# A change to a kernel

A Trainium2 kernel in raw Bass. Each change is traced through the code before it is run; then its result is given, and at the end why.

## The inputs

From the reference program:

~~~python
D_MODEL = 2048
BATCH = 1
SEQ = 256
DEPTH = 2
W_CONV = D_MODEL // 2
HEAD_DIM = 64
N_Q_HEADS = (D_MODEL // 2) // HEAD_DIM
N_KV_HEADS = N_Q_HEADS // 4
GQA_GROUP = N_Q_HEADS // N_KV_HEADS
W_ATT = N_Q_HEADS * HEAD_DIM
W_KV = N_KV_HEADS * HEAD_DIM
W_MIX = W_CONV + W_ATT
IN_SPLITS = [W_CONV, W_CONV, W_CONV, W_ATT, W_KV, W_KV, W_ATT]
W_IN = sum(IN_SPLITS)
CONV_WIDTH = 31
CONV_PAD = CONV_WIDTH // 2
WINDOW = 128
BLK = 128
NUM_BUCKETS = 32
MAX_DISTANCE = 128
PLE_DIM = 256
EPS = 1e-6
NEG = -1e30
DEPTH_2 = 1
D_MIX = D_MODEL
RWKV_HEAD = 64
RWKV_WIDTH = D_MIX // 2
RWKV_HEADS = RWKV_WIDTH // RWKV_HEAD
DECAY_LORA = 64
AAA_LORA = 64
GATE_LORA = 160
GN_EPS = 64e-5
QK_NOPE = 128
QK_ROPE = 64
V_HEAD = 128
MLA_WIDTH = D_MIX - RWKV_WIDTH
MLA_HEADS = MLA_WIDTH // V_HEAD
Q_LORA = 512
KV_LORA = 512
ROPE_THETA = 10000.0
Q_BLOCK = 128
D_FF = 5632
CONV_W = 3
NORM_EPS = 1e-6
NEG_INF = -1e30
D_IN = sum(IN_SPLITS_2)
_drawn_inputs = setup_inputs
def setup_inputs(seed=0):
    out = dict(first_inputs(seed))
    for name, value in second_inputs(seed + 1).items():
        if name != "x":
            out[name + "_2"] = value
    return out
def setup_inputs(seed=0):
    import zlib
    import numpy as np
    out = dict(_drawn_inputs(seed))
    spreads = {}
    factors = {'norm_g': 4.811,
     'conv_b': 3.686,
     'cln_g': 6.134,
     'cln_b': 7.198,
     'sink': 8.0,
     'pe_g': 3.612,
     'rwkv_w2_2': 32.399,
     'rwkv_k_k_2': 15.575,
     'rwkv_gn_w_2': 11.149,
     'rwkv_gn_b_2': 31.183,
     'mla_q_norm_g_2': 8.0,
     'mla_kv_norm_g_2': 5.586,
     'ffn_conv_b_2': 19.193,
     'rwkv_k_a_2': 3.38,
     'ffn_norm_g_2': 5.172}
    for name, (base, spread) in spreads.items():
        noise = np.random.default_rng([zlib.crc32(name.encode()), seed]).standard_normal(out[name].shape)
        drawn = base * np.exp(spread * noise) if base else spread * noise
        out[name] = jnp.asarray(drawn.astype(out[name].dtype))
    for name, factor in factors.items():
        out[name] = (out[name] * factor).astype(out[name].dtype)
    return out
~~~

## The kernel

This version passes the check below. Parts that the changes do not touch are left out, as marked.

~~~python
import numpy as np
from contextlib import ExitStack
import concourse.bass as bass
from concourse import mybir
F32 = mybir.dt.float32
F32R = mybir.dt.float32r
I32 = mybir.dt.int32
ALU = mybir.AluOpType
ACT = mybir.ActivationFunctionType
AX = mybir.AxisListType
P = 128
D = 2048
T = 256
KB = D // P
# ... lines 15 to 20 left out
UNIT = 2048
# ... lines 22 to 24 left out
RING, LEAD = 4, 2
MLA_H, NOPE, ROPE, VH = 8, 128, 64, 128
FF_KB = 5632 // P
FF_CHUNKS = (32, 12)
# ... lines 29 to 37 left out
UNITS = []
# ... lines 39 to 45 left out
NU = len(UNITS)
COLS = {}
def _cols():
    at = 0
# ... lines 50 to 60 left out
class Sig:
    def __init__(self, ctx, nc, name):
        self.sem = ctx.enter_context(nc.semaphore(name))
        self.base = 0
    def __call__(self, n):
        return self.sem, self.base + n
    def passed(self, n):
        self.base += n
    def ahead(self, n):
        now = Sig.__new__(Sig)
        now.sem, now.base = self.sem, self.base
        self.base += n
        return now
# ... lines 74 to 86 left out
class Chain:
    def __init__(self, sig):
        self.sig, self.n, self.i, self.per, self.eng = sig, 0, 0, 0, None
# ... lines 90 to 95 left out
    def __call__(self, ins):
        ins.then_inc(self.sig.sem, 1)
        self.n += 1
        self.eng.wait_ge(self.sig.sem, self.sig.base + self.n + self.i * self.per)
# ... lines 100 to 106 left out
def program(nc, xT, pT, weights, params, sinks, rel_bias, lora, positions, consts, onehot, band_mask, masks, inv_freq, table, chunk_mats, out):
    ctx = ExitStack()
    with ctx:
        word = 0
        def place(name, shape, dtype=F32, at=None):
            nonlocal word
            n = int(np.prod(shape[1:]))
            n = (n + 7) // 8 * 8
            if at is None:
                at, word = word, word + n
            assert 4 * (at + n) <= room, (name, at + n, room // 4)
            return nc.alloc_sbuf_tensor_at(name, list(shape), dtype, offset=base + 4 * at)
        base = (nc.sbuf_base + 31) // 32 * 32
# ... lines 120 to 123 left out
        whi = place("whi", [P, RING, UNIT], F32R)
# ... lines 125 to 131 left out
        rs = place("rs", [P, T])
        ssq = place("ssq", [P, T])
        sq = place("sq", [P, T])
        t0 = place("t0", [P, T + 8])
        t1 = place("t1", [P, T + 8])
        t2 = place("t2", [P, T + 8])
        t3 = place("t3", [P, T + 8])
        msk = place("msk", [P, 4, P])
        eye2 = place("eye2", [P, DH])
        small = place("small", [P, 8])
        st = place("st", [P, 3, 32])
        area = word
# ... lines 144 to 146 left out
        ps = ctx.enter_context(nc.psum_tensor("ps", [P, 8, 512], F32))
# ... lines 148 to 150 left out
        def sig(name):
            return Sig(ctx, nc, name)
        loaded = sig("loaded")
        raw_in = [sig(f"raw_in{r}") for r in range(RING)]
        hi_done, lo_done, mm_done, ev_done = sig("hi_done"), sig("lo_done"), sig("mm_done"), sig("ev_done")
        dve_chain, act_chain, pool_chain = Chain(sig("dve_step")), Chain(sig("act_step")), Chain(sig("pool_step"))
        h_new, hi_new, sq_done = sig("h_new"), sig("hi_new"), sig("sq_done")
        stat_in, stat_mm, stat_ms, stat_rt, rs_done = (sig(n) for n in ("stat_in", "stat_mm", "stat_ms", "stat_rt", "rs_done"))
        stored = sig("stored")
        def load_unit(sp, u, x=None):
            r = u % RING
            sp.dma_start(raw[:, r, :], weights[u if x is None else x, :, :]).then_inc(raw_in[r].sem, 16)
        def spread(x, n, at=1):
            dims = [list(d) for d in x.ap]
            return bass.AP(tensor=x.tensor, offset=x.offset, ap=dims[:at] + [[0, n]] + dims[at:])
        def wlo(s, a=0, b=UNIT):
            return low[:, s, a:b]
        def sp_unit(sp, u0, j, i=0):
            sp.wait_ge(mm_done.sem, 4 * i + (u0 + j + 1))
            load_unit(sp, u0 + j + RING, None if isinstance(i, int) and i == 0 else 4 * i + (u0 + j + RING))
        def act_split(act, u0, j, i=0):
            v = u0 + j + LEAD
            act.wait_ge(raw_in[v % RING].sem, 16 * i + 16 * (v // RING + 1))
            act.activation(whi[:, v % RING, :], raw[:, v % RING, :], ACT.Copy).then_inc(hi_done.sem, 1)
        def dve_split(v_, u0, j, i=0, width=UNIT):
            v = u0 + j + LEAD
            v_.wait_ge(hi_done.sem, 4 * i + (v + 1))
            v_.tensor_tensor(wlo(v % RING, 0, width), raw[:, v % RING, 0:width], whi[:, v % RING, 0:width].bitcast(F32),
                             ALU.subtract).then_inc(lo_done.sem, 1)
        def pool_split(pool, u0, j, i=0):
            v = u0 + j + LEAD
            pool.wait_ge(hi_done.sem, 4 * i + (v + 1))
            pool.tensor_tensor(wlo(v % RING), raw[:, v % RING, :], whi[:, v % RING, :].bitcast(F32),
                               ALU.subtract).then_inc(lo_done.sem, 1)
        def products(pe, u, dst, w0, op, k, start, stop):
            s = u % RING
# ... lines 187 to 193 stand in the diff
                pe.wait_ge(ev_done.sem, 4 * i + (u + 2 - need))
            b = u % 2 if bank is None else bank
# ... lines 196 to 202 stand in the diff
                body(m, 0, m)
            turns = (n - head) // 4
            done = head
            if turns > 1:
                with eng.Fori(0, turns) as i:
                    if chain:
                        chain.loop(i, per)
                    for j in range(4):
                        body(head + j, i, head + j)
                if chain:
                    chain.looped(turns)
                done += 4 * turns
            for m in range(done, n):
                body(m, 0, m)
        def together(*stages):
# ... lines 218 to 238 left out
        par_in = sig("par_in")
        x_in = [sig(f"x_in{q}") for q in range(4)]
        table_mm, table_sb, table_out = sig("table_mm"), sig("table_sb"), sig("table_out")
        sq_in = sig("sq_in")
        sqs = [place(f"sqs{x}", [P, KB, T], at=area + x * KB * 2 * T) for x in range(2)]
# ... lines 244 to 246 left out
        tb = place("tb", [HEADS, 512], at=area + KB * T)
# ... lines 248 to 255 left out
        x_lo = sig("x_lo")
        def prologue():
# ... lines 258 to 272 left out
            def _(act):
                def high(q):
                    act.wait_ge(*x_in[q](16))
                    for k in range(4 * q, 4 * q + 4):
                        act.activation(opnd[1][:, k, 0:T], hT[:, k, :], ACT.Copy, scale=par_of("norm_g", 0)[:, k:k + 1]).then_inc(hi_new.sem, 1)
                def split(v):
                    act.wait_ge(raw_in[v].sem, 16)
                    act.activation(whi[:, v, :], raw[:, v, :], ACT.Copy).then_inc(hi_done.sem, 1)
# ... lines 281 to 287 left out
                for q in range(4):
                    act.activation(quarters(sqs[0], q), quarters(hT, q), ACT.Square).then_inc(sq_in.sem, 1)
            @block.vector
            def _(v):
                v.memset(small[:, 0:1], 0.0).then_inc(ev_done.sem, 2)
                g = par_of("norm_g", 0)
                def split(u):
                    v.wait_ge(hi_done.sem, u + 1)
                    v.tensor_tensor(wlo(u), raw[:, u, :], whi[:, u, :].bitcast(F32), ALU.subtract).then_inc(lo_done.sem, 1)
# ... lines 297 to 306 left out
            def _(pool):
                pool.memset(small[:, 2:3], 0.0).then_inc(sq_done.sem, 1)
# ... lines 309 to 316 left out
        def stat_pe(pe, stat, bank=7):
            pe.matmul(ps[:, bank, 0:T], ones[:, :], ssq[:, :], start=True, stop=True).then_inc(stat[0].sem, 1)
        def stat_dve(v, stat, bank=7):
            v.wait_ge(*stat[0](1))
            v.tensor_scalar(sq[:, :], ps[:, bank, 0:T], 1.0 / D, EPS, ALU.mult, ALU.add).then_inc(stat[1].sem, 1)
            v.wait_ge(*stat[2](1))
            v.reciprocal(rs[:, :], sq[:, :]).then_inc(stat[3].sem, 1)
            v.wait_ge(*stat[3](1))
        def stat_act(act, stat):
            act.wait_ge(*stat[1](1))
            act.activation(sq[:, :], sq[:, :], ACT.Sqrt).then_inc(stat[2].sem, 1)
# ... lines 328 to 346 left out
        def ln_v(v, m, op, ln):
# ... lines 348 to 350 left out
            if m == 2:
                v.wait_ge(*ln[0](1))
                v.tensor_scalar(t0[:, 0:T], ps[:, 2, 0:T], -1.0 / (CB * P), None, ALU.mult).then_inc(ln[1].sem, 1)
                v.wait_ge(*ln[1](3))
                v.tensor_tensor(y_ln[:, :, :], y_ln[:, :, :], spread(t0[:, 0:T], CB), ALU.add).then_inc(ln[1].sem, 1)
            if m == 4:
# ... lines 357 to 359 left out
                v.reciprocal(t1[:, 0:T], t2[:, 0:T]).then_inc(ln[1].sem, 1)
# ... lines 361 to 372 left out
        def ln_a(act, m, op, l, ln):
            g, b = par_of("cln_g", l), par_of("cln_b", l)
            if m == 0:
                act.wait_ge(*ln[1](1))
                act.activation(sq8, az, ACT.Tanh, scale=0.5).then_inc(ln[2].sem, 1)
            if m == 3:
                act.wait_ge(*ln[1](4))
                act.activation(sq8, y_ln[:, :, :], ACT.Square).then_inc(ln[2].sem, 1)
            if m == 4:
                act.wait_ge(*ln[1](5))
                act.activation(t2[:, 0:T], t1[:, 0:T], ACT.Sqrt).then_inc(ln[2].sem, 1)
            if m == 5:
                act.wait_ge(*ln[1](7))
                for c in range(CB):
                    act.activation(y_ln[:, c, :], y_ln[:, c, :], ACT.Identity, scale=g[:, c:c + 1], bias=b[:, c:c + 1]).then_inc(ln[2].sem, 1)
                act.wait_ge(*ln[2](3 + CB))
                act.wait_ge(*ln[0](2))
                act.activation(sq8, y_ln[:, :, :], ACT.Tanh, scale=0.5).then_inc(ln[2].sem, 1)
            if m == 6:
                act.wait_ge(*table_out(16 * HEADS))
                act.wait_ge(*ln[1](9))
                act.activation(op[:, 0:CB, 0:T], y_ln[:, :, :], ACT.Copy).then_inc(ln[2].sem, 1)
        def phase_in(l, u0, op, nxt, ready=None, summed=None):
            conv_w = par_of("conv_w", l).rearrange("p (c k) -> p c k", k=TAPS + 1)
            stat, tanh = stat_here(), tanh_out.ahead(8)
# ... lines 398 to 412 left out
            def _(act):
                def glu(j, i, m):
# ... lines 415 to 417 left out
                    if j % 2:
                        act.wait_ge(ev_done.sem, 4 * i + (u0 + j + 3))
                        act.activation(t2[:, 0:T], t1[:, 0:T], ACT.Tanh, scale=0.5).then_inc(tanh.sem, 1)
# ... lines 421 to 426 left out
            def _(v):
# ... lines 428 to 433 left out
                def conv(part, cc):
                    y = ps[:, 4 + cc % 2, 0:T]
                    k0 = sum(taps_in_part[:part])
# ... lines 437 to 445 left out
                for m in range(44):
                    u = u0 + m
                    v.wait_ge(mm_done.sem, u + 1)
                    if m >= 16:
                        v.tensor_tensor(U[:, m - 16, :], ps[:, u % 2, 0:T], rs[:, :], ALU.mult).then_inc(ev_done.sem, 1)
                    elif m % 2 == 0:
                        v.scalar_tensor_tensor(val, ps[:, u % 2, 0:T], 0.5, rs[:, :], ALU.mult, ALU.mult).then_inc(ev_done.sem, 1)
                    else:
                        v.tensor_tensor(t1[:, 0:T], ps[:, u % 2, 0:T], rs[:, :], ALU.mult).then_inc(ev_done.sem, 1)
                    if 4 <= m < 36:
                        conv(m % 4, m // 4 - 1)
                    if m < 16 and m % 2:
                        v.wait_ge(*tanh(m // 2 + 1))
                        link(v.scalar_tensor_tensor(a_in[:, m // 2, PAD:PAD + T], t2[:, 0:T], 1.0, val, ALU.add, ALU.mult))
                    if m == 35:
                        v.memset(small[:, 4:5], 0.0).then_inc(ln[1].sem, 1)
# ... lines 462 to 465 left out
            def _(pe):
                if l == 0:
                    pe.wait_ge(*x_lo(KB))
                def body(j, i, m):
                    first = isinstance(i, int) and m == 0
# ... lines 471 to 473 left out
                    elif first:
                        pe.wait_ge(*summed(KB))
# ... lines 476 to 481 left out
            def _(pool):
                pool.wait_ge(lo_done.sem, u0 + LEAD)
# ... lines 484 to 498 left out
        def phase_attention(l, op):
# ... lines 500 to 506 left out
            with nc.Block() as block:
# ... lines 508 to 517 left out
                def _(act):
# ... lines 519 to 524 left out
                    for j in range(KV_HEADS):
                        for e in range(2):
                            act.activation(keysT[DH * e:DH * e + DH, j, :], k[DH * (j % 2):DH * (j % 2) + DH, j // 2, :], ACT.Copy).then_inc(att["keys"].sem, 1)
                    act.activation(gate_t, bz, ACT.Tanh, scale=0.5).then_inc(att["gate"].sem, 1)
                    act.wait_ge(*p_loaded(16))
                    act.activation(p_hl[:, :, 0:T], p_in[:, :, :], ACT.Copy).then_inc(p_hi.sem, 1)
                    exps(0)
                    for n in range(pairs + 2):
                        if n + 1 < pairs:
                            exps(n + 1)
                        if n < pairs:
# ... lines 536 to 539 left out
                            act.activation(probsT[:, n % 2, :, :], ps[:, b:b + 2, :], ACT.Copy).then_inc(att["probsT_read"].sem, 1)
                        if n >= 2:
                            act.wait_ge(*att["mixed"](n - 1))
                            act.activation(op[:, CB + n - 2, 0:T], mixed_t[n % 2][:, 0:T], ACT.Copy).then_inc(att["hi"].sem, 1)
                @block.vector
                def _(v):
# ... lines 546 to 549 left out
                    v.scalar_tensor_tensor(bz, gate_t, 1.0, bz, ALU.add, ALU.mult).then_inc(att["gated"].sem, 1)
                    v.wait_ge(*att["gated"](1))
# ... lines 552 to 658 left out
        sq2 = place("sq2", [P, 2, T], at=arena + 39 * T)
# ... lines 660 to 662 left out
        def phase_pe(l, u0):
            p_hl = p_hls[1 - l % 2]
            got, half, squared, summed = e_got.ahead(KB), e_half.ahead(KB), sq_new.ahead(KB), e_sum.ahead(1)
            stage = Stage()
            @stage.sync
            def _(sp):
                units(sp, u0, 2, lambda j, i, m: sp_unit(sp, u0, j, i))
            @stage.scalar
            def _(act):
                for n in range(KB):
                    act.wait_ge(*half(n + 1))
                    act.activation(e_sq[:, n, :], e_raw[:, n, :], ACT.Square, scale=2.0).then_inc(squared.sem, 1)
# ... lines 675 to 677 left out
            def _(v):
                v.wait_ge(lo_done.sem, u0 + LEAD)
# ... lines 680 to 684 left out
                v.memset(small[:, 1:2], 0.0).then_inc(ev_done.sem, 2)
            @stage.gpsimd
            def _(pool):
                link = pool_chain.start(pool)
                link(pool.memset(ssq[:, :], 0.0))
                for n in range(KB):
                    pool.wait_ge(*squared(n + 1))
                    link(pool.tensor_tensor(ssq[:, :], ssq[:, :], e_sq[:, n, :], ALU.add))
                pool.memset(small[:, 2:3], 0.0).then_inc(summed.sem, 1)
                link.end()
            @stage.tensor
            def _(pe):
                for n in range(KB):
                    u = u0 + n // 8
                    if n % 8 == 0:
                        pe.wait_ge(lo_done.sem, u + 1)
                    if n >= 4:
                        pe.wait_ge(*half(n - 3))
                    for k in range(PE_KB):
                        mm = products(pe, u, ps[:, 2 + n % 4, 0:T], (n % 8 * PE_KB + k) * P, p_hl, k, k == 0, k == PE_KB - 1)
                    mm.then_inc(got.sem, 1)
                    if n % 8 == 7:
                        pe.matmul(ps[:, 6, 0:1], ones[:, :], ones[:, 0:1], start=True, stop=True).then_inc(mm_done.sem, 1)
            return stage, summed
        def residual_step(v, link, c, add, nxt, gain, new, written, summed):
            if summed is not None:
                v.wait_ge(summed.sem, summed.base + c)
            v.tensor_tensor(t3[:, 0:T], hT[:, c, :], add, ALU.add).then_inc(new.sem, 1)
            v.wait_ge(new.sem, new.base + c + 1)
            if nxt is not None and gain is not None:
                link(v.tensor_scalar(nxt[:, c, 0:T], t3[:, 0:T], gain[:, c, :], None, ALU.mult))
                v.scalar_tensor_tensor(nxt[:, c, T:2 * T], t3[:, 0:T], gain[:, c, :], nxt[:, c, 0:T].bitcast(F32), ALU.mult, ALU.subtract).then_inc(written.sem, 1)
            elif nxt is not None:
                link(v.tensor_scalar(nxt[:, c, 0:T], t3[:, 0:T], 1.0, None, ALU.mult))
                v.tensor_tensor(nxt[:, c, T:2 * T], t3[:, 0:T], nxt[:, c, 0:T].bitcast(F32), ALU.subtract).then_inc(written.sem, 1)
            if nxt is None and gain is not None:
                link(v.tensor_scalar(hT[:, c, :], t3[:, 0:T], gain[:, c, :], None, ALU.mult))
# ... lines 722 to 728 stand in the diff
                stat = stat_here()
            if gain is not None:
                gain = gain.rearrange("p (c o) -> p c o", o=1)
            second_gain = par_of("final_g").rearrange("p (c o) -> p c o", o=1)
            last4 = u0 + n_units == NU
            new = h_new.ahead(KB)
# ... lines 735 to 740 stand in the diff
            def _(sp):
                units(sp, u0, n_units - 4 * last4, lambda j, i, m: sp_unit(sp, u0, j, i))
            @stage.scalar
            def _(act):
# ... lines 745 to 773 stand in the diff
                if squares == 2:
                    link(v.tensor_tensor(in2_gain[:, :], par_of("final_g"), par_of("attn_g"), ALU.mult))
                def body(j, i, m):
                    u = u0 + j
                    if not isinstance(i, int) or u0 + m + LEAD < NU:
                        dve_split(v, u0, j, i)
                    if (j + 1) % per_block == 0:
                        c = i * (4 // per_block) + j // per_block if not isinstance(i, int) else m // per_block
                        if e_gain is not None and j >= 8:
                            for x in range(2):
                                e = e_raw[:, i * 8 + (2 * j - 16 + x), :] if not isinstance(i, int) else e_raw[:, 2 * m - 16 + x, :]
                                g = e_gain[:, i * 8 + (2 * j - 16 + x), :] if not isinstance(i, int) else e_gain[:, 2 * m - 16 + x, :]
                                v.scalar_tensor_tensor(e, e, g, rs[:, :], ALU.mult, ALU.mult)
                        if gated:
# ... lines 788 to 798 stand in the diff
                    units(v, u0 + 8, 8, lambda j, i, m: body(j + 8, i, m + 8), link, steps * 4)
                else:
                    units(v, u0, n_units - 4 * last4, body, link, steps * 4 // per_block)
                    if last4:
                        for m in range(n_units - 4, n_units):
                            body(m, 0, m)
                link.end()
            @stage.gpsimd
            def _(pool):
                if not squares:
                    return
                link = pool_chain.start(pool)
                total, part = (ssq2[:, :, :], sq2[:, :, :]) if squares == 2 else (ssq[:, :], sq[:, :])
                pool.wait_ge(*new(1))
                link(pool.memset(total, 0.0))
                def body(c, i):
                    pool.wait_ge(squared.sem, squared.base + c + 1)
                    pool.tensor_tensor(total, total, part, ALU.add).then_inc(summed.sem, 1)
                    pool.wait_ge(summed.sem, summed.base + c + 1)
                with pool.Fori(0, KB) as i:
                    body(i, i)
                link.end()
            @stage.tensor
            def _(pe):
                def body(j, i, m):
                    half = j % per_block
# ... lines 825 to 831 stand in the diff
                    stat_pe(pe, stat)
                    units(pe, u0 + 8, 8, lambda j, i, m: body(j + 8, i, m + 8))
                else:
                    units(pe, u0, n_units, body, head=head)
            return stage
        second = area + 2 * KB * T
        uS = place("uS", [P, IN2_UNITS, T], at=arena)
        r_, k_, v_ = uS[:, 0:8, :], uS[:, 8:16, :], uS[:, 16:24, :]
        wa, g0, g1 = uS[:, 24, :], uS[:, 25, :], uS[:, 26, :]
        kpe = uS[64:128, 26, :]
        latent = uS[:, SHIFTED:IN2_UNITS, :]
        slot_block = [24, 25, 26] + [x + n for n in range(RW_B) for x in (8, 0, 16)] + list(range(SHIFTED, IN2_UNITS))
        a_gate = place("a_gate", [P, RW_B, T], at=area)
        kk = place("kk", [P, RW_B, T], at=area + 8 * T)
        bonus = place("bonus", [P, RW_B, T], at=area + 16 * T)
        inst = place("inst", [P, CH * CH], at=area + 24 * T)
        sol = place("sol", [P, CH, CH], at=area + 28 * T)
        lower = place("lower", [P, 32, P], at=area + 24 * T)
# ... lines 850 to 867 left out
        k_mix = place("k_mix", [P, 2, T], at=area + 24 * T)
# ... lines 869 to 875 left out
        ang = sq
        rs1 = place("rs1", [P, T], at=area + 23 * T)
        decay, cs, k_sq, k_inv, rk = t1, t2, t3, ssq, sq
        mx = {n: sig("mix_" + n) for n in ("lora_in", "mask_in", "prev", "got", "wa", "g", "lora_mm", "lora_t", "sqr", "cs", "exps", "sums", "top", "ln",
                                          "inv", "rk", "ready", "low_mm", "low_got", "low_out", "inst_in", "inst_ps", "solved", "sol_out", "cleared",
                                          "sol_in", "lat_sq", "lat_mm", "lat_ms", "lat_rt", "lat_rs", "lat_n", "lat_hi", "lat_lo",
                                          "ms1", "rt1", "rope_in", "causal_in", "angle", "sincos", "swap", "k_rope", "padded")}
        blk_mm, blk_ev = sig("blk_mm"), sig("blk_ev")
# ... lines 884 to 891 left out
        def phase_mix(u0, op, ready, summed):
# ... lines 893 to 924 left out
            def _(act):
                def lora_read(n):
# ... lines 927 to 932 left out
                    act.activation(a_gate[:, n, :], ps[:, 7, 0:T], ACT.Tanh, scale=0.5, bias=cols[:, 8 + n:9 + n]).then_inc(mx["lora_t"].sem, 1)
                    act.wait_ge(*mx["lora_t"](n + 1))
                    act.activation(k_mix[:, n % 2, :], a_gate[:, n, :], ACT.Identity, scale=cols[:, 16 + n:17 + n], bias=cols[:, 24 + n:25 + n])
                def key_square(n):
# ... lines 937 to 939 left out
                    act.activation(k_sq[:, 0:T], k_[:, n, :], ACT.Square, scale=par_of("k_k")[:, n:n + 1]).then_inc(mx["sqr"].sem, 1)
                def decays(n):
                    act.wait_ge(*mx["cs"](n + 1))
                    if n:
                        act.wait_ge(*mx["ready"](n))
                    act.activation(e_pos[:, :, 1:CH + 1], cs[:, 0:T].rearrange("p (c t) -> p c t", t=CH), ACT.Exp)
                    act.activation(e_neg[:, :], cs[:, 0:T], ACT.Exp, scale=-1.0).then_inc(mx["exps"].sem, 1)
                def key_scale(n):
# ... lines 948 to 950 left out
                    act.activation(k_inv[:, :], k_inv[:, :], ACT.Exp, scale=-0.5).then_inc(mx["inv"].sem, 1)
# ... lines 952 to 954 left out
                def highs(x):
                    for c in range(4):
                        act.wait_ge(*mx["lat_n"](4 * x + c + 1))
                        act.activation((c_kv, c_q)[x][:, c, 0:T], latent[:, 4 * x + c, :], ACT.Copy).then_inc(mx["lat_hi"].sem, 1)
                def evict_block(m, b):
                    n = sum(up_blocks[:m]) + b
                    act.wait_ge(*blk_mm(n + 1))
                    bank = 2 + n % 3
# ... lines 963 to 967 left out
                    act.activation(dst, src, ACT.Copy).then_inc(blk_ev.sem, 1)
# ... lines 969 to 975 left out
                def swap_halves(a):
# ... lines 977 to 979 left out
                    act.activation(swapped[32 * a:32 * a + 32, 0:4, :], qT[o:o + 32, 8:12, :], ACT.Copy).then_inc(mx["swap"].sem, 1)
                for j in range(IN2_UNITS):
# ... lines 982 to 997 left out
                    if j == SHIFTED:
                        act.activation(g0, g0, ACT.Tanh, scale=0.5)
                        act.activation(g1[0:32, :], g1[0:32, :], ACT.Tanh, scale=0.5).then_inc(mx["g"].sem, 1)
                    if j == 31:
                        act.wait_ge(ev_done.sem, u0 + 30 + 3)
                        act.wait_ge(*mx["ready"](RW_B))
                        act.activation(sqm_kv[:, :, :], latent[:, 0:4, :], ACT.Square).then_inc(mx["lat_sq"].sem, 1)
# ... lines 1005 to 1014 left out
                act.wait_ge(mm_done.sem, last + 1)
                act.wait_ge(ev_done.sem, last + 3)
                act.activation(sqm_q[:, :, :], latent[:, 4:8, :], ACT.Square).then_inc(mx["lat_sq"].sem, 1)
# ... lines 1018 to 1025 left out
                act.activation(cosT[:, :], ang[:, :], ACT.Sin, scale=0.5).then_inc(mx["sincos"].sem, 1)
# ... lines 1027 to 1031 left out
                act.wait_ge(mm_done.sem, last + 5)
# ... lines 1033 to 1050 left out
            def _(pool):
                pool.wait_ge(lo_done.sem, last + 4)
# ... lines 1053 to 1061 left out
            def _(v):
# ... lines 1063 to 1069 left out
                v.tensor_scalar(cols[:, 0:8], par_of("w0"), 0.5, None, ALU.mult)
# ... lines 1071 to 1074 left out
                def both_roots():
                    v.wait_ge(*stat[0](1))
                    link(v.tensor_scalar(sq[:, :], ps[:, 7, 0:T], EPS / D, EPS * EPS, ALU.mult, ALU.add))
                    v.scalar_tensor_tensor(sq[:, :], ps[:, 7, T:2 * T], 1.0 / D, sq[:, :], ALU.mult, ALU.add).then_inc(stat[1].sem, 1)
                    v.tensor_scalar(rs1[:, :], ps[:, 7, 0:T], 1.0 / D, EPS, ALU.mult, ALU.add).then_inc(mx["ms1"].sem, 1)
                    v.wait_ge(*stat[2](1))
                    v.reciprocal(rs[:, :], sq[:, :]).then_inc(stat[3].sem, 1)
# ... lines 1082 to 1084 left out
                def shifted(j):
                    u, c = u0 + j, slot_block[j]
                    v.wait_ge(mm_done.sem, u + 1)
                    if j:
                        v.wait_ge(*mx["got"](j))
                    v.tensor_tensor(t0[:, 1:T + 1], ps[:, u % 2, 0:T], rs[:, :], ALU.mult).then_inc(mx["prev"].sem, 1)
                    v.scalar_tensor_tensor(ps[:, 6, 0:T], ps[:, u % 2, 0:T], cols[:, 32 + c:33 + c], rs[:, :], ALU.mult, ALU.mult).then_inc(ev_done.sem, 1)
                    v.wait_ge(*mx["prev"](j + 1))
                    v.wait_ge(ev_done.sem, u + 3)
                    v.scalar_tensor_tensor(uS[:, c, :], t0[:, 0:T], mu[:, c, :], ps[:, 6, 0:T], ALU.mult, ALU.add).then_inc(mx["got"].sem, 1)
                def direct(j):
                    u = u0 + j
                    v.wait_ge(mm_done.sem, u + 1)
                    v.tensor_tensor(uS[:, slot_block[j], :], ps[:, u % 2, 0:T], rs[:, :], ALU.mult).then_inc(ev_done.sem, 1)
# ... lines 1099 to 1121 left out
                def scaled(n):
# ... lines 1123 to 1126 left out
                    v.scalar_tensor_tensor(chunks, chunks, -1.0, e_pos[:, :, 0:CH], ALU.mult, ALU.mult).then_inc(mx["ready"].sem, 1)
# ... lines 1128 to 1227 left out
                v.wait_ge(mm_done.sem, last + 1)
# ... lines 1229 to 1255 left out
                v.memset(small[:, 1:2], 0.0).then_inc(ev_done.sem, UP_UNITS)
                link.end()
            @stage.tensor
            def _(pe):
# ... lines 1260 to 1277 left out
                def lower_pe(n):
                    pe.wait_ge(*mx["ready"](n + 1))
# ... lines 1280 to 1293 left out
                for j in range(IN2_UNITS):
                    pe_unit(pe, u0, j, 0, op, ready=ready if j == 0 else None)
                    if j == 0:
                        pe.wait_ge(*summed(KB))
# ... lines 1298 to 1315 left out
                pe.wait_ge(ev_done.sem, last + 3)
                for m in range(UP_UNITS):
                    u = u0 + IN2_UNITS + m
                    s = u % RING
                    pe.wait_ge(lo_done.sem, u + 1)
# ... lines 1321 to 1324 left out
                    for b in range(up_blocks[m]):
                        if n >= 3:
                            pe.wait_ge(*blk_ev(n - 2))
                        bank = 2 + n % 3
# ... lines 1329 to 1342 left out
                    pe.matmul(ps[:, dummy, 0:1], ones[:, :], ones[:, 0:1], start=True, stop=True).then_inc(mm_done.sem, 1)
# ... lines 1344 to 1354 left out
        def phase_mla():
            scale = (NOPE + ROPE) ** -0.5
            with nc.Block() as block:
# ... lines 1358 to 1399 left out
                def _(act):
# ... lines 1401 to 1406 left out
                    for h in range(MLA_H):
# ... lines 1408 to 1412 left out
                        act.activation(pTm[:, h % 2, :, :], ps[:, 4 + h % 2, 0:3 * P].rearrange("p (x k) -> p x k", x=3), ACT.Copy).then_inc(ml["probsT_read"].sem, 1)
# ... lines 1414 to 1455 left out
        def phase_within():
            items = [(pair, sc) for pair in range(RW_B) for sc in range(2)]
            with nc.Block() as block:
# ... lines 1459 to 1528 left out
                def _(act):
                    def tokens_read(n):
# ... lines 1531 to 1537 left out
                        act.activation(chunk_ends[:, pair, sc, :, :], ps[:, 2, 2 * P:4 * P].rearrange("p (x d) -> p x d", x=2), ACT.Copy).then_inc(wi["tok_read"].sem, 1)
                    tokens_read(0)
                    for n, (pair, sc) in enumerate(items):
                        y = n % 2
                        act.wait_ge(*wi["G"](n + 1))
                        act.activation(tokA[:, y, :, DH:P], ps[:, 5, 0:P].rearrange("p (h d) -> p h d", h=2), ACT.Copy).then_inc(wi["G_read"].sem, 1)
# ... lines 1544 to 1546 left out
                        act.activation(aq[:, y, :, :], ps[:, 5, P:3 * P].rearrange("p (h d) -> p h d", h=2), ACT.Copy).then_inc(wi["aq_read"].sem, 1)
# ... lines 1548 to 1627 left out
        def phase_norm(op):
# ... lines 1629 to 1632 left out
            with nc.Block() as block:
# ... lines 1634 to 1637 left out
                def _(pe):
                    for h in range(2):
                        head_sums(pe, y, h)
                    for h in range(2):
                        pe.wait_ge(*no["sq"](h + 1))
# ... lines 1643 to 1651 left out
                def _(act):
                    act.activation(op[:, 8:16, 0:T], y_mla[:, :, :], ACT.Copy).then_inc(no["mla"].sem, 1)
                    for h in range(2):
                        act.wait_ge(*no["centred"](h + 1))
                        act.activation(half(sq_, h), half(y, h), ACT.Square).then_inc(no["sq"].sem, 1)
# ... lines 1657 to 1659 left out
                    for h in range(2):
                        act.wait_ge(*no["ln"](h + 1))
                        act.activation(half(rstd, h), half(rstd, h), ACT.Exp, scale=-0.5).then_inc(no["rstd"].sem, 1)
                    for h in range(2):
                        act.wait_ge(*no["gated"](h + 1))
                        act.activation(half(op, h)[:, :, 0:T], half(y, h), ACT.Copy).then_inc(no["hi"].sem, 1)
# ... lines 1666 to 1670 left out
                def _(v):
# ... lines 1672 to 1678 left out
                    for h in range(2):
# ... lines 1680 to 1684 left out
                            ins = v.scalar_tensor_tensor(y[:, n, :], y[:, n, :], gn_b[:, n:n + 1], bonus[:, n, :], ALU.add, ALU.add)
                        link(ins)
                        v.wait_ge(*no["g"](h + 1))
                        gate = ps[:, (6, 0)[h]:(8, 2)[h], :].rearrange("p b (c t) -> p (b c) t", c=2)
                        v.tensor_tensor(half(y, h), half(y, h), gate, ALU.mult).then_inc(no["gated"].sem, 1)
                    for h in range(2):
                        v.wait_ge(*no["hi"](h + 1))
                        v.tensor_tensor(half(op, h)[:, :, T:2 * T], half(y, h), half(op, h)[:, :, 0:T].bitcast(F32), ALU.subtract)
                    link.end()
            rw_p.passed(4)
            for n, s in no.items():
                s.passed({"lora": 16, "mla": 1}.get(n, 2))
        act_hl = place("act_hl", [P, FF_CHUNKS[0], 2 * T], F32R, at=second)
        ff_t, ff_a, hl_done = sig("ff_conv"), sig("ff_tanh"), sig("hl_done")
        def phase_ffn_up(u0, blocks, c0, op, ready=None, summed=None):
            ff_w = par_of("ff_w").rearrange("p (c k) -> p c k", k=3)
# ... lines 1701 to 1707 stand in the diff
            def _(sp):
                units(sp, u0, n_units, lambda j, i, m: sp_unit(sp, u0, j, i))
            @stage.scalar
            def _(act):
                def body(j, i, m):
# ... lines 1713 to 1718 stand in the diff
                units(act, u0, n_units, body, head=4)
            @stage.vector
            def _(v):
                link = dve_chain.start(v)
                link(v.memset(t0[:, 0:2], 0.0))
                def body(j, i, m):
                    u = u0 + j
                    c = 2 * i + j // 2
# ... lines 1727 to 1754 stand in the diff
                units(pe, u0, n_units, body, head=4)
            return stage
        def phase_out(summed):
            stat, new = stat_here(), h_new.ahead(4)
            stage = Stage()
            @stage.tensor
            def _(pe):
                pe.wait_ge(*summed(KB))
                stat_pe(pe, stat)
            @stage.scalar
            def _(act):
                stat_act(act, stat)
            @stage.vector
            def _(v):
                stat_dve(v, stat)
                for q in range(4):
                    v.tensor_tensor(quarters(hT, q), quarters(hT, q), spread(rs[:, :], 4), ALU.mult).then_inc(new.sem, 1)
            @stage.sync
            def _(sp):
                for q in range(4):
                    sp.wait_ge(*new(q + 1))
# ... lines 1776 to 1779 left out
        ready = summed = None
        for l in range(DEPTH):
            cur = 1 - l % 2
            first = phase_in(l, u, opnd[cur], opnd[1 - cur], ready, summed)
            u += 44
            if l == 0:
                together(prologue(), first)
            else:
                together(pe, mixed, gated, first)
            phase_attention(l, opnd[1 - cur])
            pe, e_summed = phase_pe(l, u)
            u += 2
            mixed = phase_residual(u, opnd[1 - cur], opnd[cur], e_gain=par_of("pe_g", l), e_summed=e_summed)
            u += 16
            last = l == DEPTH - 1
            gated = phase_residual(u, opnd[cur], opnd[1 - cur], in2_gain if last else par_of("norm_g", l + 1), gated=True,
                                   squares=1 + last, ready=mixed.written)
            u += 16
            ready, summed = gated.written, gated.summed
        together(pe, mixed, gated, phase_mix(u, opnd[1], ready, summed))
        u += IN2_UNITS + UP_UNITS
        phase_mla()
        phase_within()
        phase_chain(u)
        phase_norm(opnd[1])
        mixed = phase_residual(u, opnd[1], opnd[0], par_of("ffn_g"), squares=1)
# ... lines 1806 to 1812 stand in the diff
        down2 = phase_residual(u, act_hl, None, par_of("final_g2"), kb=FF_CHUNKS[1], squares=1, ready=up2.written)
        u += KB
        assert u == NU
        together(mixed, up, down, up2, down2, phase_out(down2.summed))
def _buckets():
    rel = np.arange(512) - 255
    half = BUCKETS // 2
    n = np.abs(rel)
    exact = half // 2
    large = exact + (np.log(np.maximum(n, 1) / exact) / np.log(MAX_DIST / exact) * (half - exact)).astype(np.int32)
    b = (rel > 0).astype(np.int32) * half + np.where(n < exact, n, np.minimum(large, half - 1))
    onehot = np.zeros((BUCKETS, 512), np.float32)
    inside = n <= WINDOW
    onehot[b[inside], np.arange(512)[inside]] = 1.0
    return onehot, np.where(inside, 0.0, NEG).astype(np.float32)[None, :]
def _tiles(w, kb):
    n = w.shape[1] // P
    return w.reshape(kb, P, n, P).transpose(2, 1, 0, 3).reshape(n, P, kb * P)
def _lay_out(x):
    units = np.zeros((NU, P, UNIT), np.float32)
    at = 0
    def put(t):
        nonlocal at
        units[at:at + len(t), :, :t.shape[2]] = t
# ... lines 1837 to 1861 left out
    gate, up, down = _tiles(x["ffn_w_gate_2"][0], KB), _tiles(x["ffn_w_up_2"][0], KB), x["ffn_w_down_2"][0]
    n0 = FF_CHUNKS[0]
    put(np.stack([gate[:n0], up[:n0]], 1).reshape(2 * n0, P, UNIT))
    t = _tiles(down[:n0 * P], n0)
# ... lines 1866 to 1935 left out
~~~

## The check

Each version is built for the chip and then run in the instruction-level simulator with its race detector on. The run must end, and the outputs must be finite and agree with the reference within bounds. A version can fail by a data race, a semaphore race, a deadlock, NaN or inf, wrong values, a read of memory that it has not written, or a refusal by the build. The simulator fills memory that was never written with NaN and refuses most reads of bytes that still belong to an earlier tile.

## Change 1, to the kernel above

~~~diff
--- before.py
+++ after.py
@@ -187,7 +187,21 @@
             pe.matmul(dst, whi[:, s, w0:w0 + P], op[:, k, 0:T], start=start, stop=False)
             pe.matmul(dst, whi[:, s, w0:w0 + P], op[:, k, T:2 * T], start=False, stop=False)
             return pe.matmul(dst, wlo(s, w0, w0 + P), op[:, k, 0:T], start=False, stop=stop)
-        def pe_unit(pe, u0, j, i, op, kb=KB, k0=0, start=True, stop=True, bank=None, need=1, ready=None):
+        cross_read = sig("cross_read")
+        crossed = place("crossed", [P, 2, T], at=area + 2 * KB * 2 * T + 40 * T)
+        def both_halves(pe, u, b, w0, op, k, start, stop):
+            s = u % RING
+            cross = ps[:, b, :], whi[:, s, w0:w0 + P], op[:, k, :]
+            if not stop:
+                pe.matmul(*cross, start=start, stop=False)
+            mm = pe.matmul(ps[:, b, 0:T], wlo(s, w0, w0 + P), op[:, k, 0:T], start=False, stop=False)
+            if stop:
+                mm = pe.matmul(*cross, start=False, stop=True)
+            return mm
+        def act_cross(act, u0, j, i, b, read):
+            act.wait_ge(mm_done.sem, 4 * i + (u0 + j + 1))
+            act.activation(crossed[:, b, :], ps[:, b, T:2 * T], ACT.Copy).then_inc(read.sem, 1)
+        def pe_unit(pe, u0, j, i, op, kb=KB, k0=0, start=True, stop=True, bank=None, need=1, ready=None, wide=False):
             u = u0 + j
             pe.wait_ge(lo_done.sem, 4 * i + (u + 1))
             if need == 1 or start:
@@ -196,7 +210,10 @@
             for k in range(kb):
                 if ready is not None:
                     pe.wait_ge(*ready(k0 + k + 1))
-                mm = products(pe, u, ps[:, b, 0:T], k * P, op, k0 + k, start and k == 0, stop and k == kb - 1)
+                if wide:
+                    mm = both_halves(pe, u, b, k * P, op, k0 + k, start and k == 0, stop and k == kb - 1)
+                else:
+                    mm = products(pe, u, ps[:, b, 0:T], k * P, op, k0 + k, start and k == 0, stop and k == kb - 1)
             mm.then_inc(mm_done.sem, 1)
         def units(eng, u0, n, body, chain=None, per=0, head=0):
             for m in range(head):
@@ -722,7 +739,7 @@
             else:
                 link(v.tensor_scalar(hT[:, c, :], t3[:, 0:T], 1.0, None, ALU.mult))
         nx_done = sig("nx_done")
-        def phase_residual(u0, op, nxt, gain=None, gated=False, per_block=1, kb=KB, e_gain=None, e_summed=None, squares=0, ready=None, flip=0):
+        def phase_residual(u0, op, nxt, gain=None, gated=False, per_block=1, kb=KB, e_gain=None, e_summed=None, squares=0, ready=None, flip=0, wide=False):
             n_units = KB * per_block
             if e_gain is not None:
                 e_gain = e_gain.rearrange("p (c o) -> p c o", o=1)
@@ -735,6 +752,7 @@
             written = nx_done.ahead(KB) if nxt is not None else None
             squared, summed = (sq_new.ahead(KB), sq_done.ahead(KB)) if squares else (None, None)
             head = 4 if ready is not None else 0
+            read = cross_read.ahead(KB) if wide else None
             stage = Stage()
             stage.written, stage.summed = written, summed
             @stage.sync
@@ -745,29 +763,33 @@
                 def body(j, i, m):
                     if not isinstance(i, int) or u0 + m + LEAD < NU:
                         act_split(act, u0, j, i)
+                    if wide and (j + 1) % per_block == 0:
+                        act_cross(act, u0, j, i, ((u0 + j) // per_block + flip) % 2, read)
+                    if squares and (not isinstance(i, int) or m > 0):
+                        square(j - 1, i)
                     if gated:
-                        if not isinstance(i, int) or u0 + m + LEAD < NU:
-                            act.wait_ge(lo_done.sem, 4 * i + (u0 + j + 3))
                         act.wait_ge(mm_done.sem, 4 * i + (u0 + j + 1))
                         act.activation(t1[:, 0:T], ps[:, (u0 + j) % 2, 0:T], ACT.Tanh, scale=0.5).then_inc(ev_done.sem, 1)
-                    if squares:
-                        c = i * 4 + j if not isinstance(i, int) else m
-                        act.wait_ge(new.sem, new.base + 4 * i + j + 1)
-                        act.wait_ge(summed.sem, summed.base + 4 * i + j)
-                        if squares == 2:
-                            act.activation(sq2[:, 0, :], t3[:, 0:T], ACT.Square)
-                            act.activation(sq2[:, 1, :], t3[:, 0:T], ACT.Square, scale=second_gain[:, c, :]).then_inc(squared.sem, 1)
-                        else:
-                            act.activation(sq[:, :], t3[:, 0:T], ACT.Square).then_inc(squared.sem, 1)
+                def square(j, i):
+                    c = i * 4 + j
+                    act.wait_ge(new.sem, new.base + 4 * i + j + 1)
+                    act.wait_ge(summed.sem, summed.base + 4 * i + j)
+                    if squares == 2:
+                        act.activation(sq2[:, 0, :], t3[:, 0:T], ACT.Square)
+                        act.activation(sq2[:, 1, :], t3[:, 0:T], ACT.Square, scale=second_gain[:, c, :]).then_inc(squared.sem, 1)
+                    else:
+                        act.activation(sq[:, :], t3[:, 0:T], ACT.Square).then_inc(squared.sem, 1)
                 if e_gain is not None:
                     units(act, u0, 8, body)
                     stat_act(act, stat)
                     units(act, u0 + 8, 8, lambda j, i, m: body(j + 8, i, m + 8))
                 else:
-                    units(act, u0, n_units - 4 * last4, body)
+                    units(act, u0, n_units - 4 * last4, body, head=4 if squares else 0)
                     if last4:
                         for m in range(n_units - 4, n_units):
                             body(m, 0, m)
+                if squares:
+                    square(KB - 1, 0)
             @stage.vector
             def _(v):
                 link = dve_chain.start(v)
@@ -788,11 +810,17 @@
                             v.wait_ge(ev_done.sem, 4 * i + (u + 3))
                             link(v.scalar_tensor_tensor(t2[:, 0:T], t1[:, 0:T], 1.0, e_raw[:, c, :], ALU.add, ALU.mult))
                             residual_step(v, link, c, t2[:, 0:T], nxt, gain, new, written, summed)
+                        elif wide:
+                            x = (u // per_block + flip) % 2
+                            v.wait_ge(read.sem, read.base + c + 1)
+                            link(v.tensor_tensor(t2[:, 0:T], ps[:, x, 0:T], crossed[:, x, :], ALU.add))
+                            v.memset(small[:, 1:2], 0.0).then_inc(ev_done.sem, per_block)
+                            residual_step(v, link, c, t2[:, 0:T], nxt, gain, new, written, summed)
                         else:
                             v.wait_ge(mm_done.sem, 4 * i + (u + 1))
                             residual_step(v, link, c, ps[:, ((u + flip * per_block) // per_block) % 2, 0:T], nxt, gain, new, written, summed)
                             v.memset(small[:, 1:2], 0.0).then_inc(ev_done.sem, per_block)
-                steps = (2 if nxt is not None else 1) + (1 if gated else 0)
+                steps = (2 if nxt is not None else 1) + (1 if gated or wide else 0)
                 if e_gain is not None:
                     units(v, u0, 8, body, link, steps * 4)
                     stat_dve(v, stat)
@@ -825,7 +853,7 @@
                     first, final = half == 0, half == per_block - 1
                     opening = isinstance(i, int) and m < per_block and ready is not None
                     pe_unit(pe, u0, j, i, op, kb=kb if per_block == 1 else KB, k0=half * KB, start=first, stop=final,
-                            bank=((u0 + j) // per_block + flip) % 2, need=1 if flip and opening else per_block, ready=ready if opening else None)
+                            bank=((u0 + j) // per_block + flip) % 2, need=1 if flip and opening else per_block, ready=ready if opening else None, wide=wide)
                 if e_gain is not None:
                     units(pe, u0, 8, body)
                     pe.wait_ge(*e_summed(1))
@@ -1701,7 +1729,7 @@
             ff_b = par_of("ff_b").rearrange("p (c o) -> p c o", o=1)
             n_units = 2 * blocks
             stat = stat_here() if ready is not None else None
-            conv_done, tanh, written = ff_t.ahead(blocks), ff_a.ahead(blocks), hl_done.ahead(blocks)
+            conv_done, tanh, written, read = ff_t.ahead(blocks), ff_a.ahead(blocks), hl_done.ahead(blocks), cross_read.ahead(n_units)
             stage = Stage()
             stage.written = written
             @stage.sync
@@ -1713,6 +1741,7 @@
                     act_split(act, u0, j, i)
                     if ready is not None and isinstance(i, int) and m == 0:
                         stat_act(act, stat)
+                    act_cross(act, u0, j, i, (u0 + j) % 2, read)
                     if j % 2:
                         act.wait_ge(conv_done.sem, conv_done.base + 2 * i + j // 2 + 1)
                         act.activation(t2[:, 0:T], t1[:, 0:T], ACT.Tanh, scale=0.5).then_inc(tanh.sem, 1)
@@ -1727,28 +1756,29 @@
                     dve_split(v, u0, j, i)
                     if ready is not None and isinstance(i, int) and m == 0:
                         stat_dve(v, stat)
-                    v.wait_ge(mm_done.sem, 4 * i + (u + 1))
+                    v.wait_ge(read.sem, read.base + 4 * i + (j + 1))
+                    v.tensor_tensor(sq[:, :], ps[:, u % 2, 0:T], crossed[:, u % 2, :], ALU.add).then_inc(ev_done.sem, 1)
+                    v.wait_ge(ev_done.sem, 4 * i + (u + 3))
                     if j % 2 == 0:
-                        v.tensor_tensor(t0[:, 2:T + 2], ps[:, u % 2, 0:T], rs[:, :], ALU.mult).then_inc(ev_done.sem, 1)
-                        v.wait_ge(ev_done.sem, 4 * i + (u + 3))
+                        link(v.tensor_tensor(t0[:, 2:T + 2], sq[:, :], rs[:, :], ALU.mult))
                         link(v.tensor_scalar(t1[:, 0:T], t0[:, 2:T + 2], ff_w[:, c + c0, 2:3], ff_b[:, c + c0, :], ALU.mult, ALU.add))
                         link(v.scalar_tensor_tensor(t1[:, 0:T], t0[:, 1:T + 1], ff_w[:, c + c0, 1:2], t1[:, 0:T], ALU.mult, ALU.add))
                         v.scalar_tensor_tensor(t1[:, 0:T], t0[:, 0:T], ff_w[:, c + c0, 0:1], t1[:, 0:T], ALU.mult, ALU.add).then_inc(conv_done.sem, 1)
                     else:
-                        v.scalar_tensor_tensor(t3[:, 0:T], ps[:, u % 2, 0:T], 0.5, rs[:, :], ALU.mult, ALU.mult).then_inc(ev_done.sem, 1)
+                        link(v.scalar_tensor_tensor(t3[:, 0:T], sq[:, :], 0.5, rs[:, :], ALU.mult, ALU.mult))
                         v.wait_ge(tanh.sem, tanh.base + c + 1)
                         link(v.scalar_tensor_tensor(t1[:, 0:T], t2[:, 0:T], 1.0, t1[:, 0:T], ALU.add, ALU.mult))
                         link(v.tensor_tensor(t3[:, 0:T], t1[:, 0:T], t3[:, 0:T], ALU.mult))
                         link(v.tensor_scalar(act_hl[:, c, 0:T], t3[:, 0:T], 1.0, None, ALU.mult))
                         v.tensor_tensor(act_hl[:, c, T:2 * T], t3[:, 0:T], act_hl[:, c, 0:T].bitcast(F32), ALU.subtract).then_inc(written.sem, 1)
                         v.wait_ge(written.sem, written.base + c + 1)
-                units(v, u0, n_units, body, link, 2 * (2 + 3), head=4)
+                units(v, u0, n_units, body, link, 2 * (3 + 4), head=4)
                 link.end()
             @stage.tensor
             def _(pe):
                 def body(j, i, m):
                     first = isinstance(i, int) and m == 0
-                    pe_unit(pe, u0, j, i, op, need=2 if first and ready is None else 1, ready=ready if first else None)
+                    pe_unit(pe, u0, j, i, op, need=2 if first and ready is None else 1, ready=ready if first else None, wide=True)
                     if first and ready is not None:
                         pe.wait_ge(*summed(KB))
                         stat_pe(pe, stat)
@@ -1806,7 +1836,7 @@
         u += 16
         up = phase_ffn_up(u, FF_CHUNKS[0], 0, opnd[0], mixed.written, mixed.summed)
         u += 2 * FF_CHUNKS[0]
-        down = phase_residual(u, act_hl, None, per_block=2, ready=up.written, flip=1)
+        down = phase_residual(u, act_hl, None, per_block=2, ready=up.written, flip=1, wide=True)
         u += 2 * KB
         up2 = phase_ffn_up(u, FF_CHUNKS[1], FF_CHUNKS[0], opnd[0])
         u += 2 * FF_CHUNKS[1]
~~~

### Trace

1. Hunks in order.
 - Hunk 1: adds semaphore `cross_read`, buffer `crossed` [P, 2, T], `both_halves`, `act_cross` and the argument `wide` of `pe_unit`. Banks 0 and 1 become full-width, 512 columns.
 - Hunk 2: `pe_unit` picks `both_halves` or `products`.
 - Hunks 3-4: `phase_residual` takes `wide` and reserves `read`.
 - Hunk 5: its scalar body gets `act_cross`. `square` moves one body later, the `lo_done` wait in `gated` goes, `head=4` is set for squares, and a trailing `square(KB - 1, 0)` is added.
 - Hunk 6: its vector body gets a wide branch (`t2`, `crossed`, the `ev_done` memset earlier), and `steps` changes.
 - Hunk 7: `wide` is passed to `pe_unit`.
 - Hunks 8-11: `phase_ffn_up` gets `read`, `act_cross`, a sum into `sq`, chain count 2*(3+4) and `wide=True`.
 - Hunk 12: `down` is wide.

2. Matmul legality. `ps[:, b, :]` is 512 fp32, which is one 2 KiB bank, and `op[:, k, :]` is 2T = 512 columns. The Trainium skill's PSUM page allows one output up to one bank. The start flag falls on the k = 0 cross product, which clears and sets the whole bank. The low product then adds to columns 0:T. At the last k the low product goes first and the cross matmul carries `stop`, so `mm_done` rides the last matmul. For `down`, half 0 has k 0..15 and half 1 has k 16..31 with start False. The sum of the two halves is the same three products as before. This closes.

3. `crossed` reuse. Unit u in up writes `crossed[u%2]` after `mm_done` u+1. PE's unit u waited for `ev_done` u+1, which means unit u-2 was evicted, and that increment sits on the add that reads `crossed`. In `down` the `ev_done` memset follows `link(...)`, which waits for the add. Block c start needs u0+2c, which is block c-2. At down to up2, the first unit needs u0, which is block 14. Each read waits `read`, so ACT and DVE do not touch the bank together. This closes.

4. Placement of `crossed`: it starts at area + 104T. `act_hl` runs from `second` = area + 32T for 64T words and ends at area + 96T. Most of the other owners nearby are in left-out lines. The growth cannot be totalled.

5. Up chain. An even unit links t0, t1, t1 (3), and an odd unit links t3, t1, t3, act_hl (4), so four units make 14 = 2*(3+4). `sq` is rewritten only after the link on its reader. In the first `up`, PE waits `summed(KB)` before `stat_pe`, so the pool's reads of `sq` are over before `stat_dve`. Down links t2 and hT, two per block and 4 per trip; `steps*4//2` = 4. This closes.

6. Delayed squares. With head=4 the dynamic j is 4..7. Trip i=0, j=4 gives `square(3, 0)`, c = 3, waiting new 4. The middle trip i=1, j=4 gives c = 7. The last trip i=2, j=7 gives c = 14, then `square(15, 0)`. For down2 (last4), n is 12: head 4, two trips to m=11, then bodies 12..15 square 11..14, and 15 trails. DVE block c waits summed c, which comes from `square(c-1)` in ACT body c, with nothing ahead of it that needs DVE block c. There is no cycle. Squares never meet `e_gain`, so `square(-1)` does not arise.

7. The removed wait, `act.wait_ge(lo_done.sem, 4 * i + (u0 + j + 3))`, preceded the tanh that increments `ev_done`. What did it order? The split for u0+j+2 opens DVE body j, so it placed the tanh after all of DVE body j-1. For m > 0, `square(j-1)` waits new(j), which DVE raises after the link that read `t1`. The overwrite of `t1` is therefore still ordered.

8. For m = 0 there is no square, because the condition is `m > 0`. The tanh of gated unit u0 then waits only `mm_done` u0+1. PE's unit u0 waited lo_done u0+1, ev_done u0+1 and `mixed.written` up to 16. `t1` is not touched by `mixed`, so its data is safe. Is the count safe?

9. In `mixed` (neither gated nor wide) the order in DVE block 15 is `residual_step(...)`, whose last instruction increments `written` to 16, then `v.memset(small[:, 1:2], 0.0).then_inc(ev_done.sem, per_block)`. That memset brings `ev_done` from u0+1 to u0+2. It comes after `written` 16 in DVE's queue, and nothing PE waits for in unit u0 requires it: the wait there is u0+1, met by block 14.

10. So two increments of `ev_done` are unordered: DVE's memset for mixed block 15, and ACT's first gated tanh, reached through written 16, PE unit u0 and mm_done u0+1. PE's unit u0+1 waits `ev_done` >= u0+2. From u0+1 either increment meets that wait. Other ACT waits in body 0: `act_split` waits `raw_in` of u0+2, loaded after mm_done u0-1, which is earlier still. The scalar queue has nothing else between, since `mixed` has squares=0. No path closes it.

11. Before the change, lo_done u0+3 came from the split that DVE issues after that memset, so the handoff of `ev_done` from DVE to ACT was ordered. The kernel makes similar handoffs elsewhere explicitly, as with `pool.wait_ge(lo_done.sem, u0 + LEAD)`. The memory itself stays ordered: block 15's bank read precedes `written` 16. The fault is in the semaphore alone. In actual timing the memset would normally finish well before a whole unit of matmuls, so values would not go wrong.

12. The other handoff, gated to the next DVE eviction, is ordered by DVE's own `ev_done` u+3 wait. Up, down, up2 and down2 increment `ev_done` from DVE only. `cross_read` has only ACT increments. These close.

13. Weighing: the wide matmuls, counts and reuse all trace clean. The one fault is the missing ordering of ACT's first gated `ev_done` increment after DVE's last mixed one, present in each layer on every schedule as an unordered pair. The forecast is a semaphore race, with some doubt whether the detector reports a pair that is so far apart in time.

Verdict before the run: it fails with a semaphore race (chance of passing: 29 in 100).

### Result

The version failed with a semaphore race.

~~~text
SemaphoreRace: Activation (I-2787) increments semaphore 108:ev_done from 64 to 65 and is not ordered after PE (I-5034)'s wait for it >= 64, which can be met by DVE (I-3464) (incremented it to 64) and also by this update: on hardware the wait may pass after either.
~~~

## Trying a fix

Step 10 found it. With `u0` = 62 in the first gated stage, DVE's last mixed `memset` raises `ev_done` to 64, ACT's first tanh to 65, and PE's unit 63 waits for 64. The tanh needs ordering after that `memset`; DVE's next split supplies it.

~~~diff
--- before.py
+++ after.py
@@ -769,4 +769,6 @@
                         square(j - 1, i)
                     if gated:
+                        if isinstance(i, int) and m == 0:
+                            act.wait_ge(lo_done.sem, u0 + 3)
                         act.wait_ge(mm_done.sem, 4 * i + (u0 + j + 1))
                         act.activation(t1[:, 0:T], ps[:, (u0 + j) % 2, 0:T], ACT.Tanh, scale=0.5).then_inc(ev_done.sem, 1)
~~~

DVE issues the split that brings `lo_done` to `u0 + 3` after the last mixed `memset`, so ACT's first gated increment follows it. That split needs only ACT's own earlier `hi_done` increment and the earlier DVE work, so no cycle arises. Later tanhs follow ACT's own increments. No count or space changes. The remaining risk is a hidden fault in the wide stages or in the placement of `crossed` among left-out owners. Chance of passing: 83 in 100.

The patched version passed the check.

The run confirms that the pair is ordered and that nothing else in the patched version is refused; it was not run on a chip. The patch cures the fault by a real order on DVE's queue. It brings back the removed wait for one trip of each gated stage, so there the first tanh also waits for the split of unit `u0 + 2`. The other handoffs of `ev_done` printed here need no mending.

## Why change 1 failed

The rule behind the message: where a wait can be met by either of two increments, the one it did not count must be ordered after the wait or after the increments it counted. The removed `act.wait_ge(lo_done.sem, 4 * i + (u0 + j + 3))` gave that order. By the code only the checker objects: the bank was read before `written` 16, and DVE's later wait needs both increments. A chip was not run.

The trace in hindsight. The forecast was right. Step 10 decided it: "From u0+1 either increment meets that wait" is the reported pair. Step 7 found what the removed wait ordered and showed why bodies after the first stay ordered.

Step 1 is false: it counts "Hunks 8-11: `phase_ffn_up`" and "Hunk 12: `down` is wide". The diff has 11 hunks: 8 to 10 are `phase_ffn_up` and 11 makes `down` wide. Step 9 is also false where it says that the last instruction of `residual_step(...)` increments `written`: in `mixed` the linked copy `link(v.tensor_scalar(hT[:, c, :], t3[:, 0:T], 1.0, None, ALU.mult))` follows it. The conclusion holds, since `written` 16 still precedes the memset.

The result settles step 13's "some doubt whether the detector reports a pair that is so far apart". Step 4 rested on left-out lines; the patched version keeps `crossed` where it is and passes. Step 11's remark on actual timing was a guess.

To carry over. When a change drops a wait before an increment, and another engine increments the same semaphore just before that point, check that the later increment is still ordered after the other one, or after each wait that counts only the other. Do this also for the first trip, where a replacement wait guarded by `m > 0` is absent.
